# A change to a kernel

A Trainium2 kernel in Tile for eight cores. Each change is traced through the code before it is run; then its result is given, and at the end why.

## The inputs

From the reference program:

~~~python
D_MODEL = 1024
BATCH = 1
SEQ = 512
DEPTH = 1
GRID_W = 64
CTX_LEN = 256
HEAD_DIM = 64
N_HEADS = 16
N_KV_HEADS = 4
GROUP = N_HEADS // N_KV_HEADS
ATTN_W = N_HEADS * HEAD_DIM
KV_W = N_KV_HEADS * HEAD_DIM
WINDOW = 128
ATTN_BLOCK = 128
ATTN_SCALE = HEAD_DIM ** -0.5
ROPE_BASE = 10000.0
ROPE_PAIRS = HEAD_DIM // 4
POOL_WINDOWS = (2, 4, 8, 16)
N_POOL_GROUPS = len(POOL_WINDOWS)
POOL_W = D_MODEL
POOL_GROUP_W = POOL_W // N_POOL_GROUPS
IN_W = ATTN_W + 2 * KV_W + POOL_W + 2 * D_MODEL
SPLIT_POINTS = (ATTN_W, ATTN_W + KV_W, ATTN_W + 2 * KV_W,
                ATTN_W + 2 * KV_W + POOL_W, ATTN_W + 2 * KV_W + POOL_W + D_MODEL)
N_EXPERTS = 32
TOP_K = 4
D_FF = D_MODEL
SWIGLU_ALPHA = 1.702
SWIGLU_LIMIT = 7.0
EXPERT_BLOCK = 128
NORM_EPS = 1e-5
NEG_INF = -1e30
kernel_name = 'hybrid_dit_gqa_pool_moe_block'
_drawn_inputs = setup_float32
def setup_float32(seed: int = 0) -> dict:
    key = jax.random.key(0)
    ks = jax.random.split(key, 24)
    def nrm(k, shape, scale):
        return jax.random.normal(k, shape, jnp.float32) * scale
    D = D_MODEL
    return {
        'x': nrm(ks[0], (BATCH, SEQ, D), 1.0),
        'c': nrm(ks[1], (BATCH, D), 1.0),
        'ctx': nrm(ks[2], (BATCH, CTX_LEN, D), 1.0),
        'c_ctx': nrm(ks[3], (D,), 1.0),
        'w_ada': nrm(ks[4], (DEPTH, D, 6 * D), 0.5 * D ** -0.5),
        'b_ada': nrm(ks[5], (DEPTH, 6 * D), 0.02),
        'norm1_g': 1.0 + nrm(ks[6], (DEPTH, D), 0.02),
        'norm2_g': 1.0 + nrm(ks[7], (DEPTH, D), 0.02),
        'w_in': nrm(ks[8], (DEPTH, D, IN_W), D ** -0.5),
        'b_in': nrm(ks[9], (DEPTH, IN_W), 0.02),
        'attn_sink': nrm(ks[10], (DEPTH, N_HEADS), 0.5),
        'w_pool': nrm(ks[11], (DEPTH, N_POOL_GROUPS, POOL_GROUP_W, POOL_GROUP_W), POOL_GROUP_W ** -0.5),
        'pool_scale': 1.0 + nrm(ks[12], (DEPTH, POOL_W), 0.02),
        'w_attn_br': nrm(ks[13], (DEPTH, ATTN_W, D), ATTN_W ** -0.5),
        'w_pool_br': nrm(ks[14], (DEPTH, POOL_W, D), POOL_W ** -0.5),
        'w_out': nrm(ks[15], (DEPTH, D, D), D ** -0.5),
        'w_router': nrm(ks[16], (DEPTH, D, N_EXPERTS), D ** -0.5),
        'b_router': nrm(ks[17], (DEPTH, N_EXPERTS), 0.01),
        'w_gu': nrm(ks[18], (DEPTH, N_EXPERTS, D, 2 * D_FF), D ** -0.5),
        'b_gu': nrm(ks[19], (DEPTH, N_EXPERTS, 2 * D_FF), 0.02),
        'w_down': nrm(ks[20], (DEPTH, N_EXPERTS, D_FF, D), D_FF ** -0.5),
        'b_down': nrm(ks[21], (DEPTH, N_EXPERTS, D), 0.02),
        'final_g': 1.0 + nrm(ks[22], (D,), 0.02),
    }
def setup_float32(seed=0):
    import zlib
    import numpy as np
    out = dict(_drawn_inputs(seed))
    spreads = {}
    factors = {'ctx': 3.335,
     'norm1_g': 8.0,
     'norm2_g': 19.682,
     'b_in': 6.552,
     'attn_sink': 8.0,
     'pool_scale': 7.963,
     'b_router': 48.84,
     'b_gu': 42.091,
     'b_down': 64.0,
     'final_g': 8.326}
    for name, (base, spread) in spreads.items():
        noise = np.random.default_rng([zlib.crc32(name.encode()), seed]).standard_normal(out[name].shape)
        drawn = base * np.exp(spread * noise) if base else spread * noise
        out[name] = __import__('jax').numpy.asarray(drawn.astype(out[name].dtype))
    for name, factor in factors.items():
        out[name] = (out[name] * factor).astype(out[name].dtype)
    return out
def setup_inputs():
    return {k: jnp.asarray(v).astype(jnp.bfloat16) for k, v in setup_float32(0).items()}
~~~

## The kernel

This version passes the check below. Parts that the changes do not touch are left out, as marked.

~~~python
import numpy as np
import ml_dtypes
import concourse.bass as bass
import concourse.tile as tile
from concourse import mybir
from concourse.libnrt import (
    TRN2_NUM_CORES_PER_NODE,
    PhysicalAddress,
    get_dma_mask_from_physical,
    logical_to_physical_core_id,
)
bf = mybir.dt.bfloat16
f32 = mybir.dt.float32
AF = mybir.ActivationFunctionType
ALU = mybir.AluOpType
AX = mybir.AxisListType
CORES8 = ("core_a", "core_b", "hbm")
D = 1024
SEQ = 512
C = 96
NE = 4
SCALE = 64.0 ** -0.5
EPS = 1e-5
WINDOW_NS = 1400
QUIET = (6500, 36000)
# ... lines 26 to 38 left out
def _consts():
# ... lines 40 to 58 left out
    left = np.where(i[None, :] >= i[:, None], 0.0, neg).astype(np.float32)
    right = np.where(i[None, :] <= i[:, None], 0.0, neg).astype(np.float32)
    ustrict = (i[:, None] < i[None, :]).astype(np.float32)
    ones = np.ones((n, n), np.float32)
    iota = np.tile(np.arange(C, dtype=np.float32)[None, :], (n, 1))
# ... lines 64 to 66 left out
    for g, w in enumerate((2, 4, 8, 16)):
        h = w // 2
        B = np.zeros((SEQ, SEQ), np.float64)
# ... lines 70 to 73 left out
        BT = B.T
# ... lines 75 to 79 left out
def kernel(tc, ins, outs):
    nc = tc.nc
    V, S, G, T = nc.vector, nc.scalar, nc.gpsimd, nc.tensor
# ... lines 83 to 86 left out
    pid = nc.partition_id()
    GROUPS = [list(range(8))]
    SYNC = mybir.DependencyInfo(mybir.DependencyClass.Sync, mybir.DependencyReason.DATA)
    with (
        tc.tile_pool(name="per", bufs=1) as per,
        tc.tile_pool(name="ring", bufs=6) as ring,
        tc.tile_pool(name="ps", bufs=4, space=bass.MemoryType.PSUM) as ps,
        tc.tile_pool(name="ps2", bufs=2, space=bass.MemoryType.PSUM) as ps2,
    ):
        def bank(shape, dt=f32):
            return ps.tile(shape, dt, tag="b", name="b")
        def rsqrt(o, v, tmp):
            yi = o.bitcast(mybir.dt.int32)
            V.tensor_scalar(yi, v.bitcast(mybir.dt.int32), 1, None, ALU.arith_shift_right)
            V.tensor_scalar(yi, yi, -1.0, 1597463007.0, ALU.mult, ALU.add)
            for _ in range(2):
                V.scalar_tensor_tensor(tmp, o, -0.5, o, ALU.mult, ALU.mult)
                V.tensor_tensor(tmp, tmp, v, ALU.mult)
                V.scalar_tensor_tensor(o, tmp, 1.5, o, ALU.add, ALU.mult)
        def bank2(shape, dt=f32):
            return ps2.tile(shape, dt, tag="b2", name="b2")
        CA = per.tile([128, 128 * 5 + C], bf, name="CA")
        ident, ones, ML, MR, US = (CA[:, i * 128:(i + 1) * 128] for i in range(5))
        IOTA = CA[:, 640:640 + C]
        am_all = per.tile([128, 16, 512], bf, name="am_all")
        attn_all, merged_all = am_all[:, 0:8, :], am_all[:, 8:16, :]
        pool_all = per.tile([128, 8, 512], bf, name="pool_all")
        out_all = am_all[0:64].rearrange("p (r h) f -> p r (h f)", h=2)
        modA = per.tile([128, 8, 2, 2], f32, name="modA")
        modB = per.tile([128, 8, 4], f32, name="modB")
        st_all = per.tile([128, 8, 132], f32, name="st_all")
        x1_all = per.tile([128, 8, 64], f32, name="x1_all")
        cols = per.tile([128, 73], f32, name="cols")
        bgu = per.tile([128, 64], f32, name="bgu")
        x1T = per.tile([128, 512], f32, name="x1T")
        PW = per.tile([C + 1, NE, 512], bf, name="PW")
        xg = per.tile([128, NE, 8, C], bf, name="xg")
        modx = per.tile([128, 4, 8], f32, name="modx")
        mhalf = per.tile([128, 2], f32, name="mhalf")
        G.memset(mhalf[:], -0.5)
        wq = []
        hold = [None]
        def chained_load(out, in_, ns):
            d = nc.sync.dma_start(out=out, in_=in_)
            after = 0
            done = sum(n for _, n in wq)
            window = 4000 if QUIET[0] < done < QUIET[1] or nch[0] > 12 else WINDOW_NS
            for prev, pns in reversed(wq):
                if after >= window:
                    tc.add_manual_dep(d.ins, prev.ins.name, SYNC, reason="stream window")
                    break
                after += pns
            if hold[0] is not None:
                tc.add_manual_dep(d.ins, hold[0].ins.name, SYNC, reason="exchange first")
                hold[0] = None
            wq.append((d, ns))
            return d
        nch = [0]
        late_pool = [None]
        def chunk(shape):
            i = nch[0]
            nch[0] += 1
            pool = ring if i < 6 or 16 <= i < 22 else late_pool[0]
            return pool.tile(shape, bf, tag="w", name="w")
        Wt = [[None] * 6 for _ in range(NE)]
        def weight_pieces():
            for part, e in (("u", 0), ("u", 1), ("d", 0), ("u", 2), ("d", 1), ("d", 2), ("u", 3), ("d", 3)):
                wg = ins["w_gu"][0, e].rearrange("(k p) f -> p k f", p=128)
                wd = ins["w_down"][0, e].rearrange("(k p) f -> p k f", p=128)
                todo = ((0, wg, 0), (1, wg, 2), (2, wg, 1), (3, wg, 3)) if part == "u" else ((4, wd, 0), (5, wd, 1))
                for slot, src, n in todo:
                    w = chunk([128, 8, 512])
                    Wt[e][slot] = w
                    for z in range(4):
                        chained_load(w[:, 2 * z:2 * z + 2, :], src[:, 2 * z:2 * z + 2, n * 512:(n + 1) * 512], 795)
                        yield
        stream = weight_pieces()
        def load_pieces(n):
            for _ in range(n):
                next(stream, None)
        cc_cm = tc.collective(
            replica_groups=GROUPS,
            shared_outs=[am_all[:], pool_all[:], modA[:], modB[:], st_all[:], x1_all[:]],
            sems=15,
        )
        with cc_cm as cc:
            sm = cc.sems
            with tc.tile_pool(name="b2p", bufs=1) as b2:
                br_cm = tc.tile_pool(name="brp", bufs=1)
                br = br_cm.__enter__()
                ar_cm = tc.tile_pool(name="early", bufs=1, side="right")
                er = ar_cm.__enter__()
                cx = er.tile([128, 2, 8], bf, name="cx")
                nc.sync.dma_start(out=cx[:, 0, :], in_=ins["c"][0].rearrange("(p k) -> p k", k=8))
                nc.scalar.dma_start(out=cx[:, 1, :], in_=ins["c_ctx"][:].rearrange("(p k) -> p k", k=8))
                wadA = er.tile([128, 8, 256], bf, name="wadA", tag="wadA")
                wada = ins["w_ada"][0].rearrange("(p k) c -> p k c", k=8)
                chained_load(wadA[:], wada[:, :, bass.ds(pid * 256, 256)], 1556)
                rowA = er.tile([56, 128], bf, name="rowA")
                nc.scalar.dma_start(out=rowA[0:8, :], in_=ins["norm1_g"][0].rearrange("(a b) -> a b", b=128))
                nc.scalar.dma_start(out=rowA[8:56, :], in_=ins["b_ada"][0].rearrange("(a b) -> a b", b=128))
                nc.scalar.dma_start(out=CA[:], in_=ca_d[:, :])
                CF = er.tile([128, 1152], f32, name="CF")
                ROT, COS, SIN = CF[:, 0:128], CF[:, 128:640], CF[:, 640:1152]
                xin = er.tile([128, 6, 1024], bf, name="xin", tag="x12")
                rows = er.tile([17, 128], bf, name="rows")
                brow = er.tile([33, 576], bf, name="brow")
                G.memset(brow[:], 0.0)
                brr = er.tile([1, 34], bf, name="brr")
                shr = er.tile([128, 8, 33], bf, name="shr")
                G.memset(shr[:], 0.0)
                V1 = er.tile([128, 6, 65], bf, name="V1")
                V.memset(V1[:, :, 64:65], 1.0)
                KT = er.tile([65, 768], bf, name="KT")
                V.memset(KT[64:65, :], 1.0)
                stdr = er.tile([33, 768], bf, name="stdr")
                V.memset(stdr[:], 0.0)
                onef = br.tile([128, 1], bf, name="onef")
# ... lines 205 to 208 left out
                win = er.tile([128, 8, 832], bf, name="win")
# ... lines 210 to 236 left out
                poolB = er.tile([128, 5, 128], bf, name="poolB")
                chained_load(poolB[:].rearrange("p a b -> p (a b)"), cp_d[bass.ds(pid // 2, 1), :, :].rearrange("g p f -> (g p) f"), 496)
                wpool = er.tile([128, 2, 128], bf, name="wpool")
                chained_load(wpool[:], ins["w_pool"][0, 0].rearrange("(a p) d -> p a d", p=128), 364)
                wadB = ring.tile([128, 8, 512], bf, tag="w", name="wadB")
                chained_load(wadB[:], wada[:, :, bass.ds(pid * 512 + 2048, 512)], 3144)
                wab = br.tile([128, 8, 128], bf, name="wab")
                wpb = br.tile([128, 8, 128], bf, name="wpb")
                wout = br.tile([128, 8, 128], bf, name="wout")
                wr = br.tile([128, 8, 32], bf, name="wr")
# ... lines 247 to 249 left out
                gurow = er.tile([64, 128], bf, name="gurow")
                tiny(gurow[:], ins["b_gu"][0].rearrange("e (j p) -> (e j) p", p=128))
                load_pieces(24)
                ET = mybir.EngineType
                ms_cm = tc.manual_schedule(engines={ET.PE, ET.Activation, ET.DVE})
                ms_cm.__enter__()
                wz = br.tile([128, 512], bf, name="wz")
                V.memset(wz[:], 0.0)
                def warm(n):
                    p = bank([128, 512])
                    for _ in range(n):
                        T.matmul(p[:], wz[:, 0:128], wz[:], start=True, stop=True)
                warm(8)
                th = er.tile([128, 16], f32, name="th")
# ... lines 264 to 266 left out
                scf = er.tile([128, 2, 8], f32, name="scf")
                V.tensor_tensor(scf[:].rearrange("p v k -> p (v k)"), th[:], cflat, ALU.mult)
                sc = er.tile([128, 2, 2, 8], bf, name="sc")
# ... lines 270 to 278 left out
                mA0 = er.tile([128, 2, 2], f32, name="mA0")
                V.tensor_copy(mA0[:], pa[:, :, 0:2])
                mA = er.tile([128, 2, 2], f32, name="mA")
                V.tensor_tensor(mA[:], mA0[:], pa[:, :, 2:4], ALU.add)
                inc = cc.remote_dma_broadcast_einops(modA[:], mA[:], remote_sem=sm[0], repeat="R p a b -> S p R a b")
                ssq = er.tile([128, 6], f32, name="ssq")
                rs1 = er.tile([128, 6], f32, name="rs1")
                rtmp = er.tile([128, 6], f32, name="rtmp")
                std = er.tile([128, 6], bf, name="std")
                rsh = er.tile([128, 2, 6], bf, name="rsh")
                xT = er.tile([128, 8, 768], bf, name="xT")
                jk = er.tile([128, 1024], bf, name="jk", tag="t1")
                rsB = er.tile([128, 768], f32, name="rsB")
                cosr = er.tile([128, 512], f32, name="cosr")
                sinr = er.tile([128, 512], f32, name="sinr")
                gs1 = er.tile([128, 2, 8], f32, name="gs1")
                wc = er.tile([128, 8, 128], bf, name="wc")
                ws = er.tile([128, 8, 320], bf, name="ws", tag="wadA")
                bro = er.tile([33, 576], bf, name="bro")
                def xtrans(t):
                    p = bank([128, 8, 128], bf)
                    for k in range(8):
                        T.transpose(p[:, k, :], xin[:, t, k * 128:(k + 1) * 128], ident)
                    return p
                def xsq(t):
                    S.activation(jk[:], xin[:, t, :], AF.Square, accum_out=ssq[:, t:t + 1])
# ... lines 305 to 318 left out
                def weave(*lists):
                    lists = [list(l) for l in lists]
                    while any(lists):
                        for l in lists:
                            if l:
                                l.pop(0)()
# ... lines 325 to 344 left out
                warm(5)
                cc.wait_inc(sm[0], inc, acquire=[modA[:]])
                V.scalar_tensor_tensor(gs1[:], mAr[:, :, 8:16], 1.0, cols[:, 16:24].unsqueeze(1).to_broadcast([128, 2, 8]), ALU.add, ALU.add)
                for v in range(2):
# ... lines 349 to 354 left out
                V.tensor_copy(b5[:, 4:6, 1, :], b5[:, 6:8, 0, :])
                def scale(lo, hi):
                    return [lambda k=k: V.tensor_scalar(ws[:, k, lo:hi], win[:, k, lo:hi], gs1[:, 0, k:k + 1], None, ALU.mult) for k in range(8)]
                def proj(w, c0, n, lo, hi, last=False):
                    p = bank([n, hi - lo])
                    for k in range(8):
                        T.matmul(p[:], w[:, k, c0:c0 + n], xT[:, k, lo:hi], start=(k == 0), stop=(last and k == 7))
                    return p
                def proj_bias(p, b0, n, lo, hi):
                    T.matmul(p[:], bro[:, b0:b0 + n], stdr[:, lo:hi], start=False, stop=True)
                n4 = lambda ap: ap.rearrange("p (n q) -> p n q", n=4)
                Q2 = er.tile([65, 4, 2, 128], bf, name="Q2")
# ... lines 367 to 389 left out
                raw = er.tile([128, 512], f32, tag="raw", name="raw")
                S.copy(raw[:], pq[:])
                t1 = er.tile([128, 512], f32, tag="t1", name="t1")
                t2 = er.tile([128, 512], f32, tag="t2", name="t2")
# ... lines 394 to 407 left out
                t1 = er.tile([128, 512], f32, tag="t1", name="t1")
                t2 = er.tile([128, 512], f32, tag="t2", name="t2")
# ... lines 410 to 417 left out
                nsink = er.tile([128, 2], f32, name="nsink")
                psink = er.tile([128, 2], f32, name="psink")
                brb = br.tile([128, 32], f32, name="brb")
# ... lines 421 to 423 left out
                un = er.tile([128, 4, 256], bf, name="un")
                def vcproj():
                    p = bank([128, 2, 64])
                    for t in (4, 5):
                        for k in range(8):
                            T.matmul(p[:, t - 4, :], xT[:, k, t * 128:(t + 1) * 128], wc[:, k, 64:128], start=(k == 0), stop=False)
                        T.matmul(p[:, t - 4, :], stdr[:, t * 128:(t + 1) * 128], bro[:, 256:320], start=False, stop=True)
                    V.tensor_tensor(V1[:, 4:6, 0:64], p[:], rs1[:, 4:6].unsqueeze(2).to_broadcast([128, 2, 64]), ALU.mult)
                def vuproj(t):
                    p = bank([128, 320])
                    T.matmul(p[:], xT[:, 0, t * 128:(t + 1) * 128], win[:, 0, 256:576], start=True, stop=False)
                    T.matmul(p[:, 0:64], stdr[:, t * 128:(t + 1) * 128], bro[:, 256:320], start=False, stop=False)
                    for k in range(1, 8):
                        T.matmul(p[:], xT[:, k, t * 128:(t + 1) * 128], win[:, k, 256:576], start=False, stop=(k == 7))
                    V.tensor_scalar(V1[:, t, 0:64], p[:, 0:64], rs1[:, t:t + 1], None, ALU.mult)
                    S.activation(un[:, t, :], p[:, 64:320], AF.Copy, scale=rs1[:, t:t + 1])
                attn = er.tile([128, 512], bf, name="attn")
                att = {}
                def band(n):
                    return max(n - 1, 0), min(n + 1, 3) + 1
                def pass1(n):
                    lo, hi = band(n)
                    nl = hi - lo
                    H = nl * 64 + 128
                    mx = er.tile([128, 2], f32, tag="mx", name="mx", bufs=2)
# ... lines 449 to 464 left out
                    nm = er.tile([128, 2], bf, tag="nm", name="nm", bufs=2)
                    V.scalar_tensor_tensor(nm[:], mx[:], -1.0, nsink[:], ALU.mult, ALU.min)
                    att[n] = nm
                def pass1b(n):
                    nm = att[n]
                    pn = bank([65, 2, 128])
                    for a in range(2):
                        T.matmul(pn[:, a, :], nm[:, a:a + 1].to_broadcast([128, 65]), ident, start=True, stop=True)
                    V.tensor_copy(Q2[64:65, n, :, :], pn[64:65])
                    es = er.tile([128, 2], f32, tag="es", name="es", bufs=2)
                    V.tensor_tensor(es[:], nm[:], psink[:], ALU.add)
                    S.activation(es[:], es[:], AF.Exp, scale=SCALE)
                    att[n] = es
                def pass2(n):
                    lo, hi = band(n)
                    kts = [4, 5] + list(range(lo, hi))
                    PT = er.tile([128, 5, 2, 128], bf, tag="PT", name="PT", bufs=2)
# ... lines 482 to 494 left out
                def pv(n):
                    es, PT, kts = att[n]
                    po = bank([128, 2, 65])
                    for a in range(2):
                        for i, kt in enumerate(kts):
                            T.matmul(po[:, a, :], PT[:, i, a, :], V1[:, kt, :], start=(i == 0), stop=(i == len(kts) - 1))
                    V.tensor_tensor(es[:], es[:], po[:, :, 64], ALU.add)
                    V.reciprocal(es[:], es[:])
                    an = er.tile([128, 2, 64], bf, tag="an", name="an", bufs=2)
                    V.tensor_tensor(an[:], po[:, :, 0:64], es[:].unsqueeze(2).to_broadcast([128, 2, 64]), ALU.mult)
                    att[n] = an
                def fin(n):
                    p = bank([128, 128], bf)
                    T.transpose(p[:], att[n][:].rearrange("p a d -> p (a d)"), ident)
                    V.tensor_copy(attn[:, n * 128:(n + 1) * 128], p[:])
                def send_attn(h):
                    return cc.remote_dma_broadcast_einops(attn_all[:, :, h * 256:(h + 1) * 256], attn[:, h * 256:(h + 1) * 256], remote_sem=sm[2 if h == 0 else 9], repeat="R p f -> S p R f")
                def ada2():
                    pa2 = bank([128, 4, 2])
                    for j in range(4):
                        for k in range(8):
                            T.matmul(pa2[:, j, :], wadB[:, k, j * 128:(j + 1) * 128], sc[:, :, 0, k], start=(k == 0), stop=(k == 7))
                    mB = br.tile([128, 4], f32, name="mB")
                    mB0 = br.tile([128, 4], f32, name="mB0")
                    V.tensor_copy(mB0[:], pa2[:, :, 0])
                    V.tensor_tensor(mB[:], mB0[:], pa2[:, :, 1], ALU.add)
                    return cc.remote_dma_broadcast_einops(modB[:], mB[:], remote_sem=sm[8], repeat="R p a -> S p R a")
# ... lines 522 to 524 left out
                diff = er.tile([128, 2, 512], bf, name="diff")
                def diffs(ct):
                    p = bank([128, 512])
                    for t in range(4):
                        o = p[:, t * 128:(t + 1) * 128]
                        lst = [(t, 1 if t == 0 else 2 if t == 3 else 0)]
                        if t > 0:
                            lst.append((t - 1, 3))
                        if t < 3:
                            lst.append((t + 1, 4))
                        for i, (src, bi) in enumerate(lst):
                            T.matmul(o, un[:, src, ct * 128:(ct + 1) * 128], poolB[:, bi, :], start=(i == 0), stop=(i == len(lst) - 1), skip_group_check=True)
                    S.copy(diff[:, ct, :], p[:])
                def pool_out():
                    pm = bank([128, 512])
                    for ct in range(2):
                        T.matmul(pm[:], wpool[:, ct, :], diff[:, ct, :], start=(ct == 0), stop=(ct == 1))
                    pl = er.tile([128, 512], bf, name="pl")
                    V.tensor_scalar(pl[:], pm[:], cols[:, 72:73], None, ALU.mult)
                    return cc.remote_dma_broadcast_einops(pool_all[:], pl[:], remote_sem=sm[1], repeat="R p f -> S p R f")
# ... lines 545 to 556 left out
                hb = br.tile([128, 2], f32, name="hb")
# ... lines 558 to 585 left out
                for g, c0 in ((0, 704), (1, 576)):
                    p = proj(win, c0, 128, 0, 512, last=True)
                    t_ = br.tile([128, 512], f32, name=f"sg{g}")
# ... lines 589 to 591 left out
                xsT = br.tile([128, 512], bf, name="xsT")
# ... lines 593 to 599 left out
                late_cm = tc.tile_pool(name="late", bufs=10, side="right", reuse_waits="tile")
                late_pool[0] = late_cm.__enter__()
                load_pieces(3)
                def warmb(n):
                    p = bank2([128, 512])
                    for _ in range(n):
                        T.matmul(p[:], wz[:, 0:128], wz[:], start=True, stop=True)
                cc.wait_inc(sm[8], ib, acquire=[modB[:]])
                V.tensor_tensor(modx[:].rearrange("p a b -> p (a b)"), modB[:].rearrange("p r j -> p (r j)"), cols[:, 24:56], ALU.add)
                my = br.tile([128, 8], f32, name="my")
# ... lines 610 to 612 left out
                wrs = br.tile([128, 32], bf, name="wrs")
                V.tensor_copy(wrs[:], wr[:, bass.ds(pid, 1), :].rearrange("p a b -> p (a b)"))
                mg = br.tile([128, 512], bf, name="mg")
                im = []
                H2 = [slice(0, 256), slice(256, 512)]
                for h in range(2):
                    hs = H2[h]
                    cc.wait_inc(sm[2 if h == 0 else 9], (i2, i3)[h], acquire=[attn_all[:, :, hs]])
                    pa_ = bank([128, 256])
                    for k in range(8):
                        T.matmul(pa_[:], wab[:, k, :], attn_all[:, k, hs], start=(k == 0), stop=(k == 7))
                    V.tensor_tensor(sg[0][:, hs], pa_[:], sg[0][:, hs], ALU.mult)
                    if h == 0:
                        cc.wait_inc(sm[1], i1, acquire=[pool_all[:]])
                    pp = bank([128, 256])
                    for k in range(8):
# ... lines 629 to 634 left out
                shb = br.tile([128, 8, 128], bf, name="shb")
# ... lines 636 to 640 left out
                c0 = br.tile([128, 32], f32, name="c0")
                V.tensor_tensor(c0[:], pc0[:], brb[:], ALU.add)
                sq = br.tile([128, 512], bf, name="sq")
                yh = br.tile([128, 2, 512], bf, name="yh")
                py = bank([128, 4, 128], bf)
                yn = br.tile([128, 512], bf, name="yn")
                st = br.tile([128, 2, 66], f32, name="st")
                ist = []
                for h in range(2):
                    hs = H2[h]
                    cc.wait_inc(sm[3 if h == 0 else 10], im[h], acquire=[merged_all[:, :, hs]])
                    po_ = bank([128, 256])
                    for k in range(8):
                        T.matmul(po_[:], wout[:, k, :], merged_all[:, k, hs], start=(k == 0), stop=(k == 7))
                    V.scalar_tensor_tensor(x1T[:, hs], po_[:], my[:, 0:1], xsT[:, hs], ALU.mult, ALU.add)
                    S.activation(yh[:, 0, hs], x1T[:, hs], AF.Copy, scale=my[:, 4:5])
                    S.activation(sq[:, hs], x1T[:, hs], AF.Square)
                    V.scalar_tensor_tensor(yh[:, 1, hs], x1T[:, hs], my[:, 4:5], yh[:, 0, hs], ALU.mult, ALU.subtract)
                    pst = bank([128, 2, 33])
                    for t in range(2):
                        ts_ = slice(h * 256 + t * 128, h * 256 + t * 128 + 128)
                        T.transpose(py[:, 2 * h + t, :], yh[:, 0, ts_], ident)
                        T.matmul(pst[:, t, 32:33], sq[:, ts_], onef[:], start=True, stop=True, skip_group_check=True)
                        for j in range(2):
                            T.matmul(pst[:, t, 0:32], yh[:, j, ts_], wrs[:], start=(j == 0), stop=(j == 1), skip_group_check=True)
                    V.tensor_copy(st[:, h, :], pst[:].rearrange("p a b -> p (a b)"))
                    ist.append(cc.remote_dma_broadcast_einops(st_all[:, :, h * 66:(h + 1) * 66], st[:, h, :], remote_sem=sm[4 if h == 0 else 11], repeat="R p f -> S p R f"))
                    S.copy(yn[:, hs], py[:, 2 * h:2 * h + 2, :].rearrange("p a b -> p (a b)"))
                iyn = cc.remote_dma_broadcast_einops(attn_all, yn[:], remote_sem=sm[5], repeat="R p f -> S p R f")
                ix = cc.remote_dma_broadcast_einops(x1_all[:], x1T[:], remote_sem=sm[6], rearrange="R p (S t) -> S p R t")
                warmb(12)
                tot = br.tile([128, 4, 32], f32, name="tot")
                rs2 = br.tile([128, 4], f32, name="rs2")
                vr2 = br.tile([128, 2, 4], f32, name="vr2")
                sv = st_all[:].rearrange("p r (t f) -> p t f r", t=4)
                L = br.tile([128, 4, 32], f32, name="L")
                Lm = b2.tile([128, 4, 4], f32, name="Lm")
                m8 = b2.tile([128, 4, 8], f32, name="m8")
                mk = b2.tile([128, 4, 4], bf, name="mk")
                for h in range(2):
                    t2_ = slice(2 * h, 2 * h + 2)
                    cc.wait_inc(sm[4 if h == 0 else 11], ist[h], acquire=[st_all[:, :, h * 66:(h + 1) * 66]])
                    V.tensor_reduce(vr2[:, 0, t2_], sv[:, t2_, 32, :], AX.X, ALU.add)
                    V.tensor_scalar(vr2[:, 0, t2_], vr2[:, 0, t2_], 1.0 / D, EPS, ALU.mult, ALU.add)
                    G.tensor_tensor(rs2[:, t2_], vr2[:, 0, t2_], mhalf[:], ALU.pow)
                    V.tensor_reduce(tot[:, t2_, :], sv[:, t2_, 0:32, :], AX.X, ALU.add)
                    for t in (2 * h, 2 * h + 1):
                        V.scalar_tensor_tensor(L[:, t, :], tot[:, t, :], rs2[:, t:t + 1], c0[:], ALU.mult, ALU.add)
                    for t in (2 * h, 2 * h + 1):
                        V.max(m8[:, t, :], L[:, t, :])
                    V.tensor_copy(Lm[:, t2_, :], L[:, t2_, bass.ds(pid * 4, 4)])
                    V.tensor_tensor(mk[:, t2_, :], Lm[:, t2_, :], m8[:, t2_, 3:4].to_broadcast([128, 2, 4]), ALU.is_ge)
                rk = b2.tile([128, 4, 4], f32, name="rk")
                V.tensor_tensor(rk[:], mk[:], rs2[:].unsqueeze(2).to_broadcast([128, 4, 4]), ALU.mult)
                ppos = bank([128, 4, 4])
                for t in range(4):
                    for t0 in range(t):
                        T.matmul(ppos[:, t, :], ones, mk[:, t0, :], start=(t0 == 0), stop=False, skip_group_check=True)
                    T.matmul(ppos[:, t, :], US, mk[:, t, :], start=(t == 0), stop=True, skip_group_check=True)
                pos = b2.tile([128, 4, 4], f32, name="pos")
                V.tensor_copy(pos[:], ppos[:])
                warmb(2)
                oh = b2.tile([128, NE, 4, C], bf, name="oh")
                ow = b2.tile([128, NE, 4, C + 1], bf, name="ow")
                h2 = attn_all.rearrange("p r (t d) -> p r t d", t=4)
                def onehot(e):
                    for t in range(4):
                        V.tensor_scalar(oh[:, e, t, :], IOTA, pos[:, t, e:e + 1], rk[:, t, e:e + 1], ALU.is_equal, ALU.mult)
                def gather(e):
                    for hf in range(2):
                        p = (bank if e < 2 else bank2)([128, 4, C])
                        for k in range(4):
                            for t in range(4):
                                T.matmul(p[:, k, :], h2[:, hf * 4 + k, t, :], oh[:, e, t, :], start=(t == 0), stop=(t == 3))
                        V.tensor_tensor(xg[:, e, hf * 4:hf * 4 + 4, :], p[:], modx[:, 1, hf * 4:hf * 4 + 4].unsqueeze(2).to_broadcast([128, 4, C]), ALU.add)
                onehot(0)
                onehot(1)
                cc.wait_inc(sm[5], iyn, acquire=[attn_all])
                gather(0)
                gather(1)
                ms_cm.__exit__(None, None, None)
                pcnt = bank([128, 4])
                for t in range(4):
                    T.matmul(pcnt[:], ones, mk[:, t, :], start=(t == 0), stop=(t == 3))
                rnd = b2.tile([128, 5], f32, name="rnd")
                V.tensor_scalar(rnd[:, 0:4], pcnt[:], C + 0.5, None, ALU.is_gt)
                for j in range(2, (SEQ + C - 1) // C):
                    V.scalar_tensor_tensor(rnd[:, 0:4], pcnt[:], j * C + 0.5, rnd[:, 0:4], ALU.is_gt, ALU.add)
                V.tensor_reduce(rnd[:, 4:5], rnd[:, 0:4], AX.X, ALU.max)
                rint = b2.tile([128, 5], mybir.dt.int32, name="rint")
                V.tensor_copy(rint[:], rnd[:])
                pj = b2.tile([128, 4, 4], f32, name="pj")
                V.tensor_copy(pj[:], pos[:])
                e4 = b2.tile([128, 4, 4], f32, name="e4")
                V.tensor_tensor(e4[:], m8[:, :, 0:4], m8[:, :, 0:1].to_broadcast([128, 4, 4]), ALU.subtract)
                S.activation(e4[:], e4[:], AF.Exp)
                den = b2.tile([128, 4], f32, name="den")
                V.tensor_reduce(den[:], e4[:], AX.X, ALU.add)
                V.reciprocal(den[:], den[:])
                ge = b2.tile([128, 4, 4], f32, name="ge")
# ... lines 741 to 744 left out
                def pw(e):
                    for t in range(4):
                        G.tensor_scalar(ow[:, e, t, 0:C], IOTA, pos[:, t, e:e + 1], ge[:, t, e:e + 1], ALU.is_equal, ALU.mult)
                    G.tensor_copy(ow[:, e, :, C], ge[:, :, e])
                    p = bank2([C + 1, 512], bf)
                    for t in range(4):
                        T.transpose(p[:, t * 128:(t + 1) * 128], ow[:, e, t, :], ident)
                    S.copy(PW[:, e, :], p[:])
                br_cm.__exit__(None, None, None)
                with tc.tile_pool(name="work", bufs=2, reuse_waits="tile") as work:
                    y = work.tile([C + 1, NE, 1024], bf, name="y", tag="y", bufs=1)
                    load_pieces(96)
                    tiny(y[C:C + 1, :, :], ins["b_down"][0:1])
                    yc = work.tile([128, 8, 512], bf, tag="yc", name="yc", bufs=1)
                    acts = {}
                    def up_h(e, hf, mid=None):
                        if hf == 0:
                            acts[e] = work.tile([128, 8, C], bf, tag="act", name="act")
                        b0 = e * 16 + hf * 4
                        up_half(Wt[e][2 * hf:2 * hf + 2], xg[:, e], bgu[:, b0:b0 + 4], bgu[:, b0 + 8:b0 + 12], acts[e][:, hf * 4:hf * 4 + 4, :], mid)
                    def up(e):
                        up_h(e, 0)
                        up_h(e, 1)
                    def up_half(wt, xe, bg, bl, dst, mid=None):
# ... lines 769 to 778 left out
                        g_ = work.tile([128, 4, C], bf, tag="g_", name="g_")
                        l_ = work.tile([128, 4, C], bf, tag="l_", name="l_")
                        t_ = work.tile([128, 4, C], bf, tag="t_", name="t_")
# ... lines 782 to 788 left out
                    RAW = (3, 5, 7)
                    def overflow(n_over):
                        with tc.If(n_over > 0):
                            with tc.For_i(0, NE, 1) as e:
                                n_e = nc.values_load(rint[0:1, bass.ds(e, 1)], min_val=0, max_val=8)
                                with tc.For_i(0, n_e, 1):
                                    overflow_expert(e)
                    def overflow_expert(e):
# ... lines 797 to 803 left out
                        scr = ring.tile([128, 8, 512], bf, tag="w", name="w")[:].rearrange("p k f -> p (k f)")
# ... lines 805 to 824 left out
                        with tc.For_i(0, 2, 1) as hf:
                            wt = []
                            for part in range(2):
                                w = ring.tile([128, 8, 512], bf, tag="w", name="w")
# ... lines 829 to 831 left out
                        with tc.For_i(0, 2, 1) as h:
                            w = ring.tile([128, 8, 512], bf, tag="w", name="w")
# ... lines 834 to 845 left out
                    def down(e):
                        act = acts[e]
                        yT = work.tile([128, 8, C], bf, tag="yT", name="yT", bufs=2)
                        for h in range(2):
                            p = bank([128, 4, C])
                            for j in range(4):
                                for f in range(8):
                                    T.matmul(p[:, j, :], Wt[e][4 + h][:, f, j * 128:(j + 1) * 128], act[:, f, :], start=(f == 0), stop=(f == 7))
                            S.activation(yT[:, 4 * h:4 * h + 4, :], p[:], AF.Copy, scale=0.5)
                        return yT
                    def down_tr(e, yT):
                        p = bank2([C, 1024], bf)
                        for k in range(8):
                            T.transpose(p[:, k * 128:(k + 1) * 128], yT[:, k, :], ident)
                        S.copy(y[0:C, e, :], p[:])
# ... lines 861 to 880 left out
                    def partial(k):
                        p = bank([128, 512])
                        for e2 in range(3):
                            T.matmul(p[:], y[:, e2, k * 128:(k + 1) * 128], PW[:, e2, :], start=(e2 == 0), stop=(e2 == 2))
                        S.activation(yc[:, k, :], p[:], AF.Copy, scale=(1.0 if k in RAW else modx[:, 3, k:k + 1]))
# ... lines 886 to 893 left out
                    epsc = work.tile([64, 1], f32, tag="epsc", name="epsc", bufs=1)
                    G.memset(epsc[:], EPS)
                    tbl = work.tile([64, 1], f32, tag="tbl", name="tbl", bufs=1)
# ... lines 897 to 900 left out
                    PIECES = [slice(0, 4), slice(4, 6), slice(6, 8)]
                    ENDS = (2, 5, 7)
                    def precombine(k):
                        pre[k] = bank([128, 512])
                        T.matmul(pre[k][:], ident, yc[:, k, :], start=True, stop=False)
                    def combine(k):
                        p = pre[k] if k in RAW else bank([128, 512])
                        T.matmul(p[:], y[:, 3, k * 128:(k + 1) * 128], PW[:, 3, :], start=k not in RAW, stop=True)
                        g2 = modx[:, 3, k:k + 1]
                        if k in RAW:
                            S.activation(yc[:, k, :], p[:], AF.Copy, scale=g2)
                        else:
                            V.scalar_tensor_tensor(yc[:, k, :], p[:], g2, yc[:, k, :], ALU.mult, ALU.add)
                        if k in ENDS:
                            i = len(iy)
                            ks = PIECES[i]
                            iy.append(cc.remote_dma_broadcast_einops(pav[:, :, ks, :], yc[:, ks, :], remote_sem=sm[12 + i], rearrange="R p k (S t) -> S p R k t"))
                    def warmc(n):
                        p = bank2([128, 512])
                        for _ in range(n):
                            T.matmul(p[:], ident, CA[:, 0:512], start=True, stop=True)
                    for h in range(2):
                        py3 = bank2([C, 512])
                        for f in range(8):
                            T.matmul(py3[:], acts[3][:, f, :], Wt[3][4 + h][:, f, :], start=(f == 0), stop=(f == 7), skip_group_check=True)
                            if h == 1 and f == 3:
                                precombine(3)
                                for k in (0, 3, 1, 2):
                                    combine(k)
                        for q in range(1 + h):
                            n_ = 512 >> h
                            S.activation(y[0:C, 3, h * 512 + q * n_:h * 512 + (q + 1) * n_], py3[:, q * n_:(q + 1) * n_], AF.Copy, scale=0.5)
                    precombine(5)
                    precombine(7)
                    for k in (4, 5, 6, 7):
                        combine(k)
                    warmc(7)
                    x2 = work.tile([128, 8, 64], f32, tag="x2", name="x2", bufs=1)
                    sq2 = xg[:, 0].rearrange("p k c -> p (k c)")[:, 0:512].rearrange("p (k t) -> p k t", k=8)
                    xf = xg[:, 1].rearrange("p k c -> p (k c)")[:, 0:512].rearrange("p (k t) -> p k t", k=8)
                    r3 = work.tile([64, 1], f32, tag="r3", name="r3", bufs=1)
                    zo = y[0:64, 0, :]
                    pss = bank([64, 1])
                    pz = [bank([64, 512], bf) for _ in range(2)]
                    cc.wait_inc(sm[6], ix, acquire=[x1_all[:]])
                    for j, ks in enumerate(PIECES):
                        nk = ks.stop - ks.start
                        cc.wait_inc(sm[12 + j], iy[j], acquire=[pav[:, :, ks, :]])
                        pf = bank([128, nk, 64])
                        for r in range(8):
                            T.matmul(pf[:], ident, pav[:, r, ks, :], start=(r == 0), stop=(r == 7))
                        V.tensor_tensor(x2[:, ks, :], pf[:], x1_all[:, ks, :], ALU.add)
                        S.activation(sq2[:, ks, :], x2[:, ks, :], AF.Square, scale=1.0 / 32.0)
                        V.tensor_tensor(xf[:, ks, :], x2[:, ks, :], cols[:, 64 + ks.start:64 + ks.stop].unsqueeze(2).to_broadcast([128, nk, 64]), ALU.mult)
                        if j == 0:
                            warmc(1)
                    def out_tr(k):
                        T.transpose(pz[k // 4][:, (k % 4) * 128:(k % 4 + 1) * 128], xf[:, k, :], ident)
# ... lines 959 to 971 left out
                    for arm in tc.SwitchCoreId([ET.Pool], n=TRN2_NUM_CORES_PER_NODE):
# ... lines 973 to 977 left out
                        if rank == 0:
                            total = 0
                            for r in range(8):
                                src = logical_to_physical_core_id(arm.logical + r, 0, trn_type="TRN2")
                                total += bin(get_dma_mask_from_physical(src, root)).count("1")
                            cc.wait_inc(sm[7], total, acquire=[out_all])
                    ms3.__exit__(None, None, None)
                    ms2.__exit__(None, None, None)
# ... lines 986 to 988 left out
~~~

## The check

Each version is built for the chip and then run in the instruction-level simulator with its race detector on. The run must end, and the outputs must be finite and agree with the reference within bounds. A version can fail by a data race, a semaphore race, a deadlock, NaN or inf, wrong values, a read of memory that it has not written, or a refusal by the build. The simulator fills memory that was never written with NaN and refuses most reads of bytes that still belong to an earlier tile. Tile gives a tile its slot at its first write; tiles of one tag take their slots in the order in which the code first writes them, while other ready work may be reordered; a deadlock over slots is found when the kernel is built.

## Change 1, to the kernel above

~~~diff
--- before.py
+++ after.py
@@ -124,6 +124,9 @@
         modx = per.tile([128, 4, 8], f32, name="modx")
         mhalf = per.tile([128, 2], f32, name="mhalf")
         G.memset(mhalf[:], -0.5)
+        CE = per.tile([1, 129], f32, name="CE")
+        G.memset(CE[:, 0:128], 1.0)
+        G.memset(CE[:, 128:129], EPS / 8.0)
         wq = []
         hold = [None]
         def chained_load(out, in_, ns):
@@ -654,13 +657,16 @@
                         T.matmul(po_[:], wout[:, k, :], merged_all[:, k, hs], start=(k == 0), stop=(k == 7))
                     V.scalar_tensor_tensor(x1T[:, hs], po_[:], my[:, 0:1], xsT[:, hs], ALU.mult, ALU.add)
                     S.activation(yh[:, 0, hs], x1T[:, hs], AF.Copy, scale=my[:, 4:5])
-                    S.activation(sq[:, hs], x1T[:, hs], AF.Square)
+                    S.activation(sq[:, hs], x1T[:, hs], AF.Square, scale=1.0 / 32.0)
                     V.scalar_tensor_tensor(yh[:, 1, hs], x1T[:, hs], my[:, 4:5], yh[:, 0, hs], ALU.mult, ALU.subtract)
-                    pst = bank([128, 2, 33])
+                for h in range(2):
+                    hs = H2[h]
+                    pst = bank2([128, 2, 33])
                     for t in range(2):
                         ts_ = slice(h * 256 + t * 128, h * 256 + t * 128 + 128)
+                        T.matmul(pst[:, t, 32:33], CE[:, 0:128], CE[:, 128:129], start=True, stop=False, skip_group_check=True)
                         T.transpose(py[:, 2 * h + t, :], yh[:, 0, ts_], ident)
-                        T.matmul(pst[:, t, 32:33], sq[:, ts_], onef[:], start=True, stop=True, skip_group_check=True)
+                        T.matmul(pst[:, t, 32:33], sq[:, ts_], onef[:], start=False, stop=True, skip_group_check=True)
                         for j in range(2):
                             T.matmul(pst[:, t, 0:32], yh[:, j, ts_], wrs[:], start=(j == 0), stop=(j == 1), skip_group_check=True)
                     V.tensor_copy(st[:, h, :], pst[:].rearrange("p a b -> p (a b)"))
@@ -668,7 +674,7 @@
                     S.copy(yn[:, hs], py[:, 2 * h:2 * h + 2, :].rearrange("p a b -> p (a b)"))
                 iyn = cc.remote_dma_broadcast_einops(attn_all, yn[:], remote_sem=sm[5], repeat="R p f -> S p R f")
                 ix = cc.remote_dma_broadcast_einops(x1_all[:], x1T[:], remote_sem=sm[6], rearrange="R p (S t) -> S p R t")
-                warmb(12)
+                warmb(5)
                 tot = br.tile([128, 4, 32], f32, name="tot")
                 rs2 = br.tile([128, 4], f32, name="rs2")
                 vr2 = br.tile([128, 2, 4], f32, name="vr2")
@@ -677,34 +683,13 @@
                 Lm = b2.tile([128, 4, 4], f32, name="Lm")
                 m8 = b2.tile([128, 4, 8], f32, name="m8")
                 mk = b2.tile([128, 4, 4], bf, name="mk")
-                for h in range(2):
-                    t2_ = slice(2 * h, 2 * h + 2)
-                    cc.wait_inc(sm[4 if h == 0 else 11], ist[h], acquire=[st_all[:, :, h * 66:(h + 1) * 66]])
-                    V.tensor_reduce(vr2[:, 0, t2_], sv[:, t2_, 32, :], AX.X, ALU.add)
-                    V.tensor_scalar(vr2[:, 0, t2_], vr2[:, 0, t2_], 1.0 / D, EPS, ALU.mult, ALU.add)
-                    G.tensor_tensor(rs2[:, t2_], vr2[:, 0, t2_], mhalf[:], ALU.pow)
-                    V.tensor_reduce(tot[:, t2_, :], sv[:, t2_, 0:32, :], AX.X, ALU.add)
-                    for t in (2 * h, 2 * h + 1):
-                        V.scalar_tensor_tensor(L[:, t, :], tot[:, t, :], rs2[:, t:t + 1], c0[:], ALU.mult, ALU.add)
-                    for t in (2 * h, 2 * h + 1):
-                        V.max(m8[:, t, :], L[:, t, :])
-                    V.tensor_copy(Lm[:, t2_, :], L[:, t2_, bass.ds(pid * 4, 4)])
-                    V.tensor_tensor(mk[:, t2_, :], Lm[:, t2_, :], m8[:, t2_, 3:4].to_broadcast([128, 2, 4]), ALU.is_ge)
                 rk = b2.tile([128, 4, 4], f32, name="rk")
-                V.tensor_tensor(rk[:], mk[:], rs2[:].unsqueeze(2).to_broadcast([128, 4, 4]), ALU.mult)
-                ppos = bank([128, 4, 4])
-                for t in range(4):
-                    for t0 in range(t):
-                        T.matmul(ppos[:, t, :], ones, mk[:, t0, :], start=(t0 == 0), stop=False, skip_group_check=True)
-                    T.matmul(ppos[:, t, :], US, mk[:, t, :], start=(t == 0), stop=True, skip_group_check=True)
                 pos = b2.tile([128, 4, 4], f32, name="pos")
-                V.tensor_copy(pos[:], ppos[:])
-                warmb(2)
                 oh = b2.tile([128, NE, 4, C], bf, name="oh")
                 ow = b2.tile([128, NE, 4, C + 1], bf, name="ow")
                 h2 = attn_all.rearrange("p r (t d) -> p r t d", t=4)
-                def onehot(e):
-                    for t in range(4):
+                def onehot(e, ts=(0, 1, 2, 3)):
+                    for t in ts:
                         V.tensor_scalar(oh[:, e, t, :], IOTA, pos[:, t, e:e + 1], rk[:, t, e:e + 1], ALU.is_equal, ALU.mult)
                 def gather(e):
                     for hf in range(2):
@@ -713,8 +698,31 @@
                             for t in range(4):
                                 T.matmul(p[:, k, :], h2[:, hf * 4 + k, t, :], oh[:, e, t, :], start=(t == 0), stop=(t == 3))
                         V.tensor_tensor(xg[:, e, hf * 4:hf * 4 + 4, :], p[:], modx[:, 1, hf * 4:hf * 4 + 4].unsqueeze(2).to_broadcast([128, 4, C]), ALU.add)
-                onehot(0)
-                onehot(1)
+                for h in range(2):
+                    t2_ = slice(2 * h, 2 * h + 2)
+                    cc.wait_inc(sm[4 if h == 0 else 11], ist[h], acquire=[st_all[:, :, h * 66:(h + 1) * 66]])
+                    V.tensor_reduce(vr2[:, 0, t2_], sv[:, t2_, 32, :], AX.X, ALU.add)
+                    G.tensor_tensor(rs2[:, t2_], vr2[:, 0, t2_], mhalf[:], ALU.pow)
+                    V.tensor_reduce(tot[:, t2_, :], sv[:, t2_, 0:32, :], AX.X, ALU.add)
+                    for t in (2 * h, 2 * h + 1):
+                        V.scalar_tensor_tensor(L[:, t, :], tot[:, t, :], rs2[:, t:t + 1], c0[:], ALU.mult, ALU.add)
+                    for t in (2 * h, 2 * h + 1):
+                        V.max(m8[:, t, :], L[:, t, :])
+                    V.tensor_tensor(mk[:, t2_, :], L[:, t2_, bass.ds(pid * 4, 4)], m8[:, t2_, 3:4].to_broadcast([128, 2, 4]), ALU.is_ge)
+                    V.tensor_tensor(rk[:, t2_, :], mk[:, t2_, :], rs2[:, t2_].unsqueeze(2).to_broadcast([128, 2, 4]), ALU.mult)
+                    ppos = bank([128, 2, 4])
+                    for t in (2 * h, 2 * h + 1):
+                        for t0 in range(t):
+                            T.matmul(ppos[:, t - 2 * h, :], ones, mk[:, t0, :], start=(t0 == 0), stop=False, skip_group_check=True)
+                        T.matmul(ppos[:, t - 2 * h, :], US, mk[:, t, :], start=(t == 0), stop=True, skip_group_check=True)
+                    if h == 0:
+                        warmb(7)
+                    V.tensor_copy(pos[:, t2_, :], ppos[:])
+                    if h == 0:
+                        V.tensor_copy(Lm[:, 0:2, :], L[:, 0:2, bass.ds(pid * 4, 4)])
+                    onehot(0, (2 * h, 2 * h + 1))
+                    onehot(1, (2 * h, 2 * h + 1))
+                V.tensor_copy(Lm[:, 2:4, :], L[:, 2:4, bass.ds(pid * 4, 4)])
                 cc.wait_inc(sm[5], iyn, acquire=[attn_all])
                 gather(0)
                 gather(1)
@@ -919,21 +927,25 @@
                         p = bank2([128, 512])
                         for _ in range(n):
                             T.matmul(p[:], ident, CA[:, 0:512], start=True, stop=True)
-                    for h in range(2):
-                        py3 = bank2([C, 512])
+                    for i, (lo, hi) in enumerate(((0, 512), (512, 768), (768, 1024))):
+                        py3 = bank2([C, hi - lo])
                         for f in range(8):
-                            T.matmul(py3[:], acts[3][:, f, :], Wt[3][4 + h][:, f, :], start=(f == 0), stop=(f == 7), skip_group_check=True)
-                            if h == 1 and f == 3:
+                            T.matmul(py3[:], acts[3][:, f, :], Wt[3][4 + lo // 512][:, f, lo % 512:lo % 512 + hi - lo], start=(f == 0), stop=(f == 7), skip_group_check=True)
+                            if i == 1 and f == 4:
                                 precombine(3)
-                                for k in (0, 3, 1, 2):
+                                for k in (0, 3):
                                     combine(k)
-                        for q in range(1 + h):
-                            n_ = 512 >> h
-                            S.activation(y[0:C, 3, h * 512 + q * n_:h * 512 + (q + 1) * n_], py3[:, q * n_:(q + 1) * n_], AF.Copy, scale=0.5)
-                    precombine(5)
+                            if i == 1 and f == 6:
+                                for k in (1, 2):
+                                    combine(k)
+                            if i == 2 and f == 4:
+                                precombine(5)
+                                combine(4)
+                                combine(5)
+                        S.activation(y[0:C, 3, lo:hi], py3[:], AF.Copy, scale=0.5)
                     precombine(7)
-                    for k in (4, 5, 6, 7):
-                        combine(k)
+                    combine(6)
+                    combine(7)
                     warmc(7)
                     x2 = work.tile([128, 8, 64], f32, tag="x2", name="x2", bufs=1)
                     sq2 = xg[:, 0].rearrange("p k c -> p (k c)")[:, 0:512].rearrange("p (k t) -> p k t", k=8)
~~~

### Trace

1. The diff, hunk by hunk.
   - `per` gains `CE`, [1,129] f32, with two Pool memsets.
   - `sq` gets scale 1/32. The `h` loop splits in two. `pst` moves from tag `b` to tag `b2`, and its column 32 becomes a two-matmul group.
   - `warmb(12)` becomes `warmb(5)`.
   - The routing block moves below `gather` and produces `mk`, `rk`, `ppos`, `pos` and `oh` per half. The 1/D, EPS `tensor_scalar` goes. `Lm` is copied later. `onehot` gains `ts`.
   - `py3` goes from two pieces of 512 to 512, 256, 256, and `precombine`/`combine` are redistributed inside them.

2. Statistics arithmetic. `Square` with scale 1/32 gives x²/1024, and `onef` sums one core's 128 channels. `CE[:, 0:128]` is 1.0 and `CE[:, 128:129]` is EPS/8, so the K=1 matmul puts EPS/8 in each of 128 outputs. `tensor_reduce` over `r` adds eight cores: mean square plus EPS. That is exactly what the removed `tensor_scalar(1.0 / D, EPS)` made, so `pow` with `mhalf` reads the same quantity.

3. Does another start destroy the EPS seed in `pst`? For t=0 the PE issues CE (start=True, column 32), a transpose into `py`, then sq (start=False). The Trainium skill's PSUM page states that a start clears bits over its whole 2 KiB bank, and that a 2-byte transpose clears its bank likewise. `py` is tag `b` and `pst` tag `b2`, so that transpose clears another bank. Column 32's bit is still set and sq adds. The j=0 start on columns 0:32 then clears bits, but column 32 is complete and data survives. For t=1, CE restarts at element 65, and its sq follows before the next start in `pst`. The seed survives in both trips.

4. Legality of the seed. Both operands are f32 in SBUF at partition 0, K=1, M=128, N=1. The memsets write bytes 0–511 and 512–515 before the PE reads, and Tile orders Pool against PE. Output is fp32 in PSUM. Legal and initialised.

5. Does the split loop wait on itself? The first loop waits for `im[0]` and `im[1]`, both sent before it; it writes `x1T`, `yh`, `sq` for both halves at disjoint `hs`. The second loop reads `yh` and `sq`. `py` takes its slot at its first transpose, after both `po_`. In tag `b2`, `pst` h=0 and h=1 take two slots; `warmb(5)` takes the one freed by the h=0 copy into `st`, already issued on DVE. `S.copy(yn)` for h=0 and the h=1 transposes share `py`'s bank; Tile serialises the pair. No cycle.

6. Routing, h=0: the wait on sm[4] acquires columns 0:66 of `st_all`, i.e. t=0,1 at 33 each. `vr2`, `rs2`, `tot`, `L`, `m8`, `mk`, `rk` are written for t=0,1. `ppos[:, 0]` gets US·mk0; `ppos[:, 1]` gets ones·mk0 + US·mk1. `pos[:, 0:2]` is copied, then `onehot` for experts 0 and 1 reads only t=0,1. h=1: sm[11] covers 66:132; `ppos[:, 0]` gets mk0, mk1 and US·mk2; `ppos[:, 1]` gets mk0..mk2 and US·mk3. Each group finishes before the next start in that bank. Ranks equal the old ones.

7. Are any reads ahead of writers? `mk` now reads `L` at `bass.ds(pid * 4, 4)` directly; both inputs are SBUF at partition 0, with the shape [128,2,4]. `Lm` gets 0:2 in trip h=0 and 2:4 after the loop, before the gate arithmetic that follows `gather`. `rs2` comes from Pool, reading a DVE result and feeding DVE; Tile inserts both waits. `gather` runs after both halves of `oh[:, 0]` and `oh[:, 1]`. All bytes have writers.

8. `warmb(7)` stands between `ppos` and its copy. It uses tag `b2` and nobody reads it; the copy depends only on the `ppos` matmuls. Harmless.

9. Final pieces. i=0 uses Wt[3][4] columns 0:512. i=1 uses Wt[3][5] 0:256, i=2 uses 256:512. Output [96,256] f32 is 1024 bytes, one bank. Third `py3` needs the first slot, released by the i=0 activation, issued earlier.

10. Does `combine` see finished `y`? k=0..3 read columns 0:512, written by the i=0 activation before trip i=1. k=4,5 read 512:768, written at the end of i=1, before i=2 at f==4. k=6,7 read 768:1024, after the loop. `combine(3)` precedes `combine(2)`, which sends slice 0:4; 4 precedes 5; 6 precedes 7. `iy` gains indices 0, 1, 2. `precombine` precedes every RAW k. The function's local `i` does not touch the loop's. At most `pre` plus a few rotating banks are live in tag `b`, each with an issued reader.

11. Space, since `per` grows and lives through the last phase. In bytes, padded to 32: ring 49152, late 81920, `per` 45600, `b2p` about 6816, printed `work` tiles 29280. Sum 212768; `CE` adds 544, giving 213312. The Trainium skill gives about 208 KiB usable, 212992. The old sum leaves only 224 bytes for every tile in the left-out overflow and gate lines. The left-out tiles and the exact reserve decide this, so the total cannot be settled from printed lines. It stays an open build risk.

12. Weighing. Arithmetic, bits, slots and send order all closed. The riskiest new access is the start=False sq matmul onto the EPS seed, closed by `py` being in another bank and by sq preceding the j=0 start. The one open matter is the 544 bytes of `CE` against a nearly full partition, which would be a build refusal. The forecast is a pass, with that reservation.

Verdict before the run: it passes the check (chance of passing: 69 in 100).

### Result

The version was refused by the build.

~~~text
ValueError: Not enough space for pool "work" with 28.59375 kb per partition, max_allocated=0 in MemoryType.SB. There was 28.125 kb per partition left
Pool allocated at kernel.py:836
~~~

## Trying a fix

Step 11 found this. Pool `work` asks for 28.59375 kb, 29280 bytes, and 28800 remain: 480 short. `CE` takes 544, so 29344 remained without it. A repair may add at most 64 bytes; reusing `ones` spares the row and leaves the transient pools unchanged.

~~~diff
--- before.py
+++ after.py
@@ -125,7 +125,6 @@
         mhalf = per.tile([128, 2], f32, name="mhalf")
         G.memset(mhalf[:], -0.5)
-        CE = per.tile([1, 129], f32, name="CE")
-        G.memset(CE[:, 0:128], 1.0)
-        G.memset(CE[:, 128:129], EPS / 8.0)
+        CE = per.tile([1, 1], bf, name="CE")
+        G.memset(CE[:], EPS / 8.0)
         wq = []
         hold = [None]
@@ -665,5 +664,5 @@
                     for t in range(2):
                         ts_ = slice(h * 256 + t * 128, h * 256 + t * 128 + 128)
-                        T.matmul(pst[:, t, 32:33], CE[:, 0:128], CE[:, 128:129], start=True, stop=False, skip_group_check=True)
+                        T.matmul(pst[:, t, 32:33], ones[0:1, :], CE[:], start=True, stop=False, skip_group_check=True)
                         T.transpose(py[:, 2 * h + t, :], yh[:, 0, ts_], ident)
                         T.matmul(pst[:, t, 32:33], sq[:, ts_], onef[:], start=False, stop=True, skip_group_check=True)
~~~

`CE` becomes one bf16 element, padded to 32 bytes, so 29312 bytes should remain for the 29280 that `work` asks. Both seed operands are bf16 at partition 0 and give EPS/8 in all 128 outputs. Rounding EPS/8 to bf16 moves EPS by under half a percent, negligible beside the mean square. The remaining risk is a fault in the reordered routing or final pieces that the refusal hid. Chance of passing: 83 in 100.

The patched version passed the check.

The run confirms the smaller `CE` and the `ones` row; no run was made on a chip. It does not test the seed's value alone: that `ones` holds 1.0 in row 0 fits `_consts` and the count matmuls, but the packing of `CA` is left out. The patch cures the fault and gives up only the f32 seed. "A repair may add at most 64 bytes" binds only pools open beside `work`.

## Why change 1 failed

A pool must fit, with padding, in what the pools open beside it leave. The rule is the build's own; the padding to 32 bytes comes from the description of Tile pools, and one partition of data reserves its bytes on all 128. `per` stays open to the end, so a row used only for the `pst` seed was still held when the last phase allocated its tiles. Before the change, a margin of 64 bytes protected these lines.

On a chip. The build refuses this version, so no program exists and nothing reaches a chip.

The trace in hindsight. Step 11 reached the right place and turned away. It wrote 213312 against a limit of 212992, an excess of 320, then left the matter "an open build risk", and step 12 forecast a pass.

Its sum of printed tiles was right. The false step was the claim that the left-out tiles kept the matter open: they can only add to a sum already 320 over, so only a limit above 212992 could have saved the build. The message points the other way. With the printed pools at 184032 bytes, 28800 left implies 212832, which is 160 below 212992; the printed lines do not tell whether left-out tiles or a lower exact limit take those 160 bytes.

The count also shows a passing kernel packed to the edge. A permanent 544-byte tile there was the warning: 512 of its bytes held ones that `CA` already held, and its last reader came before `br` closes. The patched version shows that one bf16 element fits in the margin.

To carry over. When a change adds even a one-partition tile to a pool that stays open while others are allocated, add up, padded, the pools open together at each of those allocations. If the sum lands at or over the approximate limit, weigh a build refusal as the likely result, and check whether an existing constant can serve or whether the tile's last reader comes before a shorter-lived pool closes.
